# A change to a kernel

A Trainium2 kernel in Tile. Each change is traced through the code before it is run; then its result is given, and at the end why.

## The inputs

From the reference program:

~~~python
D_MODEL = 1024
BATCH = 1
SEQ = 512
DEPTH = 1
CHUNK = 64
HG_HEADS = 8
HG_DK = 64
HG_DV = 64
HG_WIDTH = HG_HEADS * HG_DK
CONV_WIDTH = 512
CONV_K = 3
N_BRANCH = 2
PEER_HEADS = 8
PEER_NKEYS = 128
PEER_N = PEER_NKEYS * PEER_NKEYS
PEER_QDIM = 256
PEER_HALF = PEER_QDIM // 2
PEER_TOPK = 16
PEER_BLOCK = 128
EPS = 1e-6
IN_SPLITS = [HG_WIDTH] * 4 + [CONV_WIDTH] * 3 + [N_BRANCH * D_MODEL]
IN_COLS = sum(IN_SPLITS)
GRID_W = 64
CTX_LEN = 256
N_MIXERS = 2
N_A_LAYERS = (DEPTH + N_MIXERS - 1) // N_MIXERS
N_B_LAYERS = DEPTH // N_MIXERS
POOL_WINDOWS = (2, 4, 8, 16)
POOL_GROUPS = 4
POOL_GROUP_DIM = D_MODEL // POOL_GROUPS
NA_HEADS = 16
NA_HEAD_DIM = D_MODEL // NA_HEADS
WIN_H = 8
WIN_W = 16
COL_BAND = 2 * WIN_W
D_FF = 2816
CONV_W = 3
ADA_CHUNKS = 6
NEG_INF = -1e30
_drawn_inputs = setup_inputs
def setup_inputs(seed=0):
    out = dict(first_inputs(seed))
    for name, value in second_inputs(seed + 1).items():
        if name != "x":
            out[name + "_2"] = value
    return out
def setup_inputs(seed=0):
    import zlib
    import numpy as np
    out = dict(_drawn_inputs(seed))
    spreads = {}
    factors = {'hg_lb_logits': 4.496,
     'hg_out_norm_g': 10.971,
     'norm_final_g': 2.747,
     'mix_pre_g_2': 10.828,
     'mix_post_g_2': 11.461,
     'ffn_pre_g_2': 2.702,
     'ffn_post_g_2': 11.958,
     'ffn_conv_b_2': 7.491,
     'norm_ffn_g': 3.525}
    for name, (base, spread) in spreads.items():
        noise = np.random.default_rng([zlib.crc32(name.encode()), seed]).standard_normal(out[name].shape)
        drawn = base * np.exp(spread * noise) if base else spread * noise
        out[name] = __import__('jax').numpy.asarray(drawn.astype(out[name].dtype))
    for name, factor in factors.items():
        out[name] = (out[name] * factor).astype(out[name].dtype)
    return out
~~~

## The kernel

This version passes the check below. Parts that the changes do not touch are left out, as marked.

~~~python
from contextlib import ExitStack
import concourse.bass as bass
import concourse.tile as tile
from concourse import mybir
from concourse._compat import with_exitstack
F32 = mybir.dt.float32
F32R = mybir.dt.float32r
F16 = mybir.dt.float16
U8 = mybir.dt.uint8
I32 = mybir.dt.int32
U32 = mybir.dt.uint32
AF = mybir.ActivationFunctionType
OP = mybir.AluOpType
AX = mybir.AxisListType
PSUM = bass.MemoryType.PSUM
DRAM = bass.MemoryType.DRAM
P = 128
T = 512
D = 1024
KC = D // P
NT = T // P
EPS = 1e-6
NEG = -3.0e38
NH = 8
NFF = 22
NCAND = 112
GRP = 8
WG = 4
WB = 8
SB = 32
RAW = 2
FINE = 3
TG = 128
ND = T - TG
NEARLY = 72
LAG = 4
LRB = 3
STEP = 4.0
RATE = (0.8, 1.0, 2.8)
DV = (0, 4, 4)
VEC = {}
# ... lines 42 to 50 left out
NVEC = _n
class Weights:
    def __init__(self, nc, pool, sources):
        self.nc, self.pool, self.src = nc, pool, sources
        self.raw, self.parts, self.used = [], [], 0
    def load(self, n):
        while len(self.raw) < min(n, len(self.src)):
            src, k, _ = self.src[len(self.raw)]
            raw = self.pool.tile([P, k, P], F32, name="wraw", tag="wraw", bufs=RAW)
            self.nc.sync.dma_start(raw, src)
            self.raw.append(raw)
    def split(self, n):
        nc = self.nc
        while len(self.parts) < min(n, len(self.src)):
            i = len(self.parts)
            self.load(i + 1)
            raw, (_, k, dv) = self.raw[i], self.src[i]
            hi = self.pool.tile([P, k, P], F32R, name="whi", tag="whi", bufs=FINE)
            nc.scalar.copy(hi, raw)
            lo = self.pool.tile([P, k, P], F32R, name="wlo", tag="wlo", bufs=FINE)
            for e, a, b in ((nc.gpsimd, 0, k - dv), (nc.vector, k - dv, k)):
                if a < b:
                    e.tensor_tensor(lo[:, a:b], raw[:, a:b], hi[:, a:b].bitcast(F32), OP.subtract)
            self.parts.append((hi, lo))
            self.raw[i] = None
            self.load(i + RAW)
    def get(self):
        self.split(self.used + 1)
        w = self.parts[self.used]
        self.parts[self.used] = None
        self.used += 1
        self.split(self.used + FINE - 1)
        return w
@with_exitstack
def block_kernel(ctx, tc, I, out, dbg=None):
    nc = tc.nc
    dbg = dbg or {}
    def dump(name, t):
        if name in dbg:
            nc.sync.dma_start(dbg[name], t)
    cst = ctx.enter_context(tc.tile_pool(name="cst", bufs=1))
    wp = ctx.enter_context(tc.tile_pool(name="wp", bufs=2))
    ps = ctx.enter_context(tc.tile_pool(name="ps", bufs=4, space=PSUM))
    dram = ctx.enter_context(tc.tile_pool(name="dram", bufs=1, space=DRAM))
    ctx.enter_context(tc.manual_schedule())
    HF, HQ, HV, HGATE, CB, CC, CH, GA = 4, 0, 8, 12, 16, 20, 24, 28
    order = [("f", 0), ("q", 0), ("v", 0), ("f", 1), ("q", 1), ("v", 1)]
    order += [(k, c) for c in (0, 1) for k in ("cc", "ch", "cb")]
    order += [("g", 0), ("g", 1)]
    order += [(k, c) for c in (2, 3) for k in ("f", "q", "v")]
    order += [(k, c) for c in (2, 3) for k in ("cc", "ch", "cb")]
    order += [("g", 2), ("g", 3)]
    base = {"f": HF, "q": HQ, "v": HV, "g": HGATE, "cb": CB, "cc": CC, "ch": CH}
    AHEAD = 2
    gates = [(m, b) for m in range(KC) for b in range(2)]
    seq = []
    def use(src, k=KC, dv=0):
        seq.append((src, k, dv))
    for k, c in order:
        use(I["w_in"][base[k] + c])
    for m, b in gates[:2 * AHEAD]:
        use(I["w_in"][GA + 8 * b + m])
    for m in range(KC):
        use(I["w_br"][m])
        for k, b in gates[2 * (m + AHEAD):2 * (m + AHEAD + 1)]:
            use(I["w_in"][GA + 8 * b + k])
    for m in range(KC):
        use(I["w_out"][m])
    for m in range(16):
        use(I["w_q"][m])
    for j in range(NEARLY):
        use(I["u"][j], dv=DV[0])
    for j in range(P + GRP):
        if NEARLY <= j < P:
            use(I["u"][j], dv=DV[2])
        if j >= GRP:
            use(I["v"][j // GRP - 1, j % GRP], dv=DV[2] if NEARLY <= j < P else DV[1])
        if j == P + 4:
            use(I["pool_w"][0])
    use(I["pool_w"][1])
    for f in range(NFF):
        for b in range(2):
            use(I["w_up"][f + NFF * b])
    for m in range(KC):
        for k in range(0, NFF, KC):
            n = min(KC, NFF - k)
            use(I["w_down"][m][:, k:k + n], n)
    W = Weights(nc, wp, seq)
    vec = cst.tile([P, NVEC], F32, name="vec")
    nc.sync.dma_start(vec, I["vecs"])
    xa = cst.tile([P, KC, T], F32, name="xa")
    for c in range(0, KC, 2):
        nc.sync.dma_start(xa[:, c:c + 2], I["xT"][:, c:c + 2])
    W.load(2)
    ident = cst.tile([P, P], F32, name="ident")
    nc.sync.dma_start(ident, I["ident"])
    iof = cst.tile([P, P], F32, name="iof")
    nc.sync.dma_start(iof, I["iota"])
    ones = cst.tile([P, P], F32, name="ones")
    nc.vector.memset(ones, 1.0)
    hones = cst.tile([P, P], F32, name="hones")
    nc.vector.memset(hones, 0.0)
    nc.vector.memset(hones[:64, :64], 1.0)
    nc.vector.memset(hones[64:, 64:], 1.0)
    hh = cst.tile([P, KC, T], F32R, name="hh")
    hl = cst.tile([P, KC, T], F32R, name="hl")
    h = (hh, hl)
    mods = cst.tile([P, 48], F32, name="mods")
    cs = cst.tile([P, 8], F32, name="cs")
    def V(name, i, n=1):
        o, w = VEC[name]
        return vec[:, o + i:o + i + n]
    def acc_tile(name="acc"):
        return ps.tile([P, T], F32, name=name, tag="acc", bufs=3)
    def aux_tile(name="aux", shape=None):
        return ps.tile(shape or [P, T], F32, name=name, tag="aux", bufs=5)
    def split(src, hi, lo, lo_engine=None):
        nc.scalar.copy(hi, src)
        (lo_engine or nc.vector).tensor_tensor(lo, src, hi.bitcast(F32), OP.subtract)
    def mm3(acc, w, wc, x, xc, n, first=True, last=True, t0=0):
        hi, lo = w
        xh, xl = x
        acc = acc[:, :T - t0]
        for k in range(n):
            nc.tensor.matmul(acc, hi[:, wc + k], xh[:, xc + k, t0:], start=first and k == 0, stop=False)
            nc.tensor.matmul(acc, hi[:, wc + k], xl[:, xc + k, t0:], start=False, stop=False)
            nc.tensor.matmul(acc, lo[:, wc + k], xh[:, xc + k, t0:], start=False,
                             stop=last and k == n - 1)
    def product(x, t0=0):
        w = W.get()
        acc = acc_tile()
        mm3(acc, w, 0, x, 0, KC, t0=t0)
        return acc
    def inv_root(ms, rc, r):
        nc.vector.reciprocal(rc, ms)
        nc.scalar.activation(r, rc, AF.Sqrt)
        nc.vector.scalar_tensor_tensor(rc, r, -0.5, r, op0=OP.mult, op1=OP.mult)
        nc.vector.tensor_tensor(rc, rc, ms, OP.mult)
        nc.vector.scalar_tensor_tensor(r, rc, 1.5, r, op0=OP.add, op1=OP.mult)
    def inv_rms_wide(ss, pool, n, ms):
        rc, r = [pool.tile([P, T], F32, name=k, tag="hn" + k, bufs=1) for k in ("rc", "r")]
        nc.vector.tensor_scalar(ms, ss, 1.0 / n, EPS, op0=OP.mult, op1=OP.add)
        inv_root(ms, rc, r)
        return r
    def tokens(ss):
        ms = cst.tile([P, NT], F32, name="ms", tag="ms", bufs=2)
        for t in range(NT):
            junk = cst.tile([P, P], F32, name="diag", tag="diag", bufs=1)
            nc.vector.scalar_tensor_tensor(junk, ss[:, t * P:(t + 1) * P], 1.0, ident, op0=OP.mult,
                                           op1=OP.mult, accum_out=ms[:, t:t + 1])
        nc.vector.tensor_scalar(ms, ms, 1.0 / D, EPS, op0=OP.mult, op1=OP.add)
        return ms
    def spread_tokens(r):
        d = cst.tile([P, NT, P], F32, name="rdiag", tag="rdiag", bufs=1)
        nc.vector.tensor_tensor(d, ident[:, None].to_broadcast([P, NT, P]),
                                r[:, :, None].to_broadcast([P, NT, P]), OP.mult)
        rb = aux_tile("rb")
        nc.tensor.matmul(rb, ones, d.rearrange("p n t -> p (n t)"), start=True, stop=True)
        return rb
    def inv_tokens(ms):
        rc = cst.tile([P, NT], F32, name="rc", tag="rc", bufs=2)
        r = cst.tile([P, NT], F32, name="rt", tag="rt", bufs=2)
        inv_root(ms, rc, r)
        return r
    def inv_rms(ss):
        return spread_tokens(inv_tokens(tokens(ss)))
    def raw_split(c, gain):
        nc.scalar.activation(hh[:, c], xa[:, c], AF.Copy, scale=gain)
        nc.vector.scalar_tensor_tensor(hl[:, c], xa[:, c], gain, hh[:, c].bitcast(F32),
                                       op0=OP.mult, op1=OP.subtract)
    def square(src, pool, scale=1.0, bufs=2):
        sq = pool.tile([P, T], F32, name="sq", tag="sq", bufs=bufs)
        nc.scalar.activation(sq, src, AF.Square, scale=scale)
        return sq
    def add_square(total, src, pool, first, scale=1.0):
        if first:
            nc.scalar.activation(total, src, AF.Square, scale=scale)
        else:
            nc.vector.tensor_tensor(total, total, square(src, pool, scale), OP.add)
    def over_features(sq, first=True, last=True, ss=None):
        ss = ss or aux_tile("ss")
        nc.tensor.matmul(ss, ones, sq, start=first, stop=last)
        return ss
    later = []
    def flush():
        todo = later[:]
        later.clear()
        for f in todo:
            f()
    with ExitStack() as st:
        pa = st.enter_context(tc.tile_pool(name="pa", bufs=1))
        yah = pa.tile([P, 4, T], F32R, name="yah")
        yal = pa.tile([P, 4, T], F32R, name="yal")
        ybh = pa.tile([P, 4, T], F32R, name="ybh")
        ybl = pa.tile([P, 4, T], F32R, name="ybl")
        r0 = pa.tile([P, T], F32, name="r0")
        lb = pa.tile([P, 4], F32, name="lb")
        lbm = pa.tile([P, 4], F32, name="lbm")
        le = pa.tile([P, 2, 4], F32, name="le")
        l0, l1 = V("lb0", 0, 4), V("lb1", 0, 4)
        nc.vector.tensor_tensor(lbm, l0, l1, OP.max)
        nc.vector.tensor_tensor(le[:, 0], l0, lbm, OP.subtract)
        nc.vector.tensor_tensor(le[:, 1], l1, lbm, OP.subtract)
        nc.scalar.activation(le, le, AF.Exp)
        nc.vector.tensor_tensor(lbm, le[:, 0], le[:, 1], OP.add)
        nc.vector.reciprocal(lbm, lbm)
        nc.vector.tensor_tensor(lb, le[:, 0], lbm, OP.mult)
        nc.vector.tensor_scalar(lbm, lb, -1.0, 1.0, op0=OP.mult, op1=OP.add)
        nc.scalar.activation(cs, V("c", 0, 8), AF.Sigmoid)
        nc.vector.tensor_tensor(cs, cs, V("c", 0, 8), OP.mult)
        masks = pa.tile([P, 8, P], U8, name="masks")
        with tc.tile_pool(name="pn", bufs=1) as pn:
            for c in range(KC):
                raw_split(c, V("norm_mix_g", c))
                if c == 1:
                    W.split(1)
            sq0 = pn.tile([P, T], F32, name="sq0")
            for c in range(KC):
                add_square(sq0, xa[:, c], pn, c == 0)
            mf = pn.tile([P, 8, P], F32, name="mf")
            nc.sync.dma_start(mf, I["masks"])
            nc.gpsimd.tensor_copy(masks, mf)
            acc0 = product(h)
            nc.scalar.copy(r0, inv_rms(over_features(sq0)))
        def ada():
            blocks = [(n, c) for n in range(12) for c in range(KC)]
            raws, ready = [], []
            def load():
                if len(raws) < len(blocks):
                    n, c = blocks[len(raws)]
                    raws.append(pa.tile([P, T], F32, name="araw", tag="araw", bufs=3))
                    nc.sync.dma_start(raws[-1], I["ada_w"][n][:, c])
            def columns(n, a):
                pt = aux_tile("pt", [P, 4, P])
                for k in range(4):
                    nc.tensor.transpose(pt[:, k], a[:, k * P:(k + 1) * P], ident)
                nc.vector.tensor_reduce(mods[:, 4 * n:4 * n + 4], pt, AX.X, OP.add)
            load()
            load()
            for i, (n, c) in enumerate(blocks):
                raw = raws[i]
                raws[i] = None
                if c == 0:
                    a = pa.tile([P, T], F32, name="aacc", tag="aacc", bufs=2)
                    nc.vector.tensor_scalar(a, raw, cs[:, c:c + 1], None, op0=OP.mult)
                else:
                    nc.vector.scalar_tensor_tensor(a, raw, cs[:, c:c + 1], a, op0=OP.mult, op1=OP.add)
                load()
                if c == 3 and ready:
                    later.append(ready.pop())
                if c == KC - 1:
                    ready.append(lambda n=n, a=a: columns(n, a))
                yield
            later.append(ready.pop())
        adas = ada()
        def adapt(n=2):
            for _ in range(n):
                next(adas, None)
        gt = {}
        def gate():
            m, b = gates.pop(0)
            acc = product(h)
            g = pa.tile([P, T], F32, name="gt", tag=f"gt{b}", bufs=AHEAD + 1)
            nc.vector.tensor_tensor(g, acc, r0, OP.mult)
            nc.scalar.activation(g, g, AF.Sigmoid)
            gt[m, b] = g
        with tc.tile_pool(name="ph", bufs=1) as ph:
            kps, prs = [], []
            for i in range(2):
                kp = ph.tile([P, 2, T], F32, name=f"kp{i}")
                nc.gpsimd.memset(kp[64:, 0], 0.0)
                nc.gpsimd.memset(kp[:64, 1], 0.0)
                pr = ph.tile([P, 2, 10, P], F32, name=f"pr{i}")
                nc.gpsimd.memset(pr[:, :, 0:4], 0.0)
                kps.append(kp)
                prs.append(pr)
            fs, qs, vs, gs, conv = {}, {}, {}, {}, {}
            def halves():
                return ((s, slice(64 * s, 64 * s + 64)) for s in range(2))
            def finish(kind, c, acc):
                def normed(name, bufs=2):
                    t = ph.tile([P, T], F32, name=name, tag=name, bufs=bufs)
                    nc.vector.tensor_tensor(t, acc, r0, OP.mult)
                    return t
                if kind == "f":
                    f = normed("f")
                    nc.scalar.activation(f, f, AF.Sigmoid)
                    nc.vector.tensor_scalar(f, f, lbm[:, c:c + 1], lb[:, c:c + 1],
                                            op0=OP.mult, op1=OP.add)
                    for s, q in halves():
                        nc.vector.tensor_scalar(kps[c % 2][q, s], f[q], -1.0, 1.0,
                                                op0=OP.mult, op1=OP.add)
                    fs[c] = f
                elif kind == "q":
                    qc = normed("qc")
                    sg = ph.tile([P, T], F32, name="sgq", tag="sg", bufs=1)
                    nc.scalar.activation(sg, qc, AF.Sigmoid)
                    nc.vector.scalar_tensor_tensor(qc, qc, 0.125, sg, op0=OP.mult, op1=OP.mult)
                    qs[c] = qc
                elif kind == "v":
                    vt = normed("vt", 1)
                    def turn():
                        pv = aux_tile("pv", [P, NT, P])
                        for t in range(NT):
                            nc.tensor.transpose(pv[:, t], vt[:, t * P:(t + 1) * P], ident)
                        v = ph.tile([P, NT, P], F32, name="v", tag="v", bufs=2)
                        nc.scalar.copy(v, pv)
                        vs[c] = v
                    later.append(turn)
                elif kind == "g":
                    g = normed("sgg")
                    sg = ph.tile([P, T], F32, name="sgg1", tag="sg", bufs=1)
                    nc.scalar.activation(sg, g, AF.Sigmoid)
                    nc.vector.tensor_tensor(g, g, sg, OP.mult)
                    gs[c] = g
                elif kind == "cc":
                    cc = normed("cc", 1)
                    nc.gpsimd.tensor_tensor(cc, cc, r0, OP.mult)
                    conv["cc"] = cc
                elif kind == "ch":
                    z = ph.tile([P, T + 2], F32, name="z", tag="z", bufs=1)
                    nc.gpsimd.memset(z[:, 0:2], 0.0)
                    nc.vector.tensor_tensor(z[:, 2:], acc, conv["cc"], OP.mult)
                    y = conv["cc"]
                    nc.vector.tensor_scalar(y, z[:, 0:T], V("conv_w", c), None, op0=OP.mult)
                    for i in (1, 2):
                        nc.vector.scalar_tensor_tensor(y, z[:, i:T + i], V("conv_w", 4 * i + c), y,
                                                       op0=OP.mult, op1=OP.add)
                    nc.gpsimd.tensor_tensor(y, y, r0, OP.mult)
                    conv["y"] = y
                elif kind == "cb":
                    y = conv["y"]
                    nc.vector.tensor_tensor(y, y, acc, OP.mult)
                    split(y, ybh[:, c], ybl[:, c], nc.gpsimd)
                    dump(f"yb{c}", y)
            idx = {(t, t): t for t in range(4)}
            idx.update({(1, 0): 4, (3, 2): 5, (2, 0): 6, (3, 0): 7, (2, 1): 8, (3, 1): 9})
            def hgrn(c):
                qc, tot, kp, pr = qs[c], fs[c], kps[c % 2], prs[c % 2]
                def scores(mi):
                    for s in range(2):
                        sc = aux_tile("sc", [P, NT, P])
                        for t in range(NT):
                            b = slice(t * P, (t + 1) * P)
                            nc.tensor.matmul(sc[:, t], kp[:, s, b], qc[:, b], start=True, stop=True)
                        nc.vector.copy_predicated(
                            pr[:, s, 0:4], masks[:, mi:mi + 1].to_broadcast([P, NT, P]), sc)
                def blocks(pairs, o):
                    for s in range(2):
                        sc = aux_tile("sc", [P, NT, P])
                        for i, (tb, sb) in enumerate(pairs):
                            nc.tensor.matmul(sc[:, i], kp[:, s, sb * P:(sb + 1) * P],
                                             qc[:, tb * P:(tb + 1) * P], start=True, stop=True)
                        nc.scalar.copy(pr[:, s, o:o + len(pairs)], sc[:, :len(pairs)])
                scores(7)
                nc.vector.tensor_tensor(qc, qc, tot, OP.mult)
                yield
                for li in range(9):
                    m = 1 << li
                    if li < 7:
                        scores(li)
                    elif li == 7:
                        blocks([(1, 0), (3, 2)], 4)
                    else:
                        blocks([(2, 0), (3, 0), (2, 1), (3, 1)], 6)
                        yield
                        break
                    nb = T // (2 * m)
                    tv = tot.rearrange("p (b two) -> p b two", two=2)
                    qv = qc.rearrange("p (b two m) -> p b two m", two=2, m=m)
                    nc.vector.tensor_tensor(qv[:, :, 1], qv[:, :, 1],
                                            tv[:, :, 0:1].to_broadcast([P, nb, m]), OP.mult)
                    for s, q in halves():
                        kv = kp[q, s].rearrange("p (b two m) -> p b two m", two=2, m=m)
                        nc.gpsimd.tensor_tensor(kv[:, :, 0], kv[:, :, 0],
                                                tv[q, :, 1:2].to_broadcast([64, nb, m]), OP.mult)
                    tot = ph.tile([P, nb], F32, name="tot", tag=f"tot{li}", bufs=2)
                    nc.vector.tensor_tensor(tot, tv[:, :, 0], tv[:, :, 1], OP.mult)
                    yield
                po = aux_tile("po")
                for s, q in halves():
                    for t in range(NT):
                        for sb in range(t + 1):
                            nc.tensor.matmul(po[q, t * P:(t + 1) * P], vs[c][:, sb, q],
                                             pr[:, s, idx[t, sb]], start=sb == 0, stop=sb == t)
                osq = ph.tile([P, T], F32, name="osq", tag="osq", bufs=1)
                nc.scalar.activation(osq, po, AF.Square)
                yield
                pss = aux_tile("pss")
                nc.tensor.matmul(pss, hones, osq, start=True, stop=True)
                r = inv_rms_wide(pss, ph, 64, osq)
                yield
                nc.vector.scalar_tensor_tensor(r, po, V("hg_out_norm_g", c), r, op0=OP.mult, op1=OP.mult)
                nc.vector.tensor_tensor(r, r, gs[c], OP.mult)
                dump(f"ya{c}", r)
                split(r, yah[:, c], yal[:, c], nc.gpsimd)
            gens, queue, ready = [], list(range(4)), set()
            def advance():
                for g in gens[:]:
                    if next(g, "end") == "end":
                        gens.remove(g)
                if queue and queue[0] in ready and len(gens) < 2:
                    gens.append(hgrn(queue.pop(0)))
            for i, (kind, c) in enumerate(order):
                acc = product(h) if i else acc0
                flush()
                finish(kind, c, acc)
                advance()
                if i > 3:
                    adapt()
                if kind == "v":
                    ready.add(c)
            flush()
            while gens or queue:
                if len(gates) > 2 * (KC - AHEAD):
                    gate()
                    adapt()
                advance()
        with tc.tile_pool(name="pm", bufs=1) as pm:
            mh = pm.tile([P, KC, T], F32R, name="mh")
            ml = pm.tile([P, KC, T], F32R, name="ml")
            while len(gates) > 2 * (KC - AHEAD):
                gate()
                adapt()
            def merge(m, pa_, pb_):
                a, b = gt[m, 0], gt[m, 1]
                nc.vector.tensor_tensor(a, pa_, a, OP.mult)
                nc.vector.tensor_tensor(b, pb_, b, OP.mult)
                nc.gpsimd.tensor_tensor(a, a, b, OP.add)
                def halve():
                    split(a, mh[:, m], ml[:, m])
                if m < KC - 1:
                    later.append(halve)
                else:
                    halve()
            for m in range(KC):
# ... lines 487 to 490 left out
                mm3(pb_, w, 4, (ybh, ybl), 0, 4)
                flush()
                merge(m, pa_, pb_)
                adapt()
# ... lines 495 to 500 left out
            sq1 = pm.tile([P, T], F32, name="sq1")
# ... lines 502 to 512 left out
            r1 = cst.tile([P, T], F32, name="r1", tag="r1", bufs=1)
# ... lines 514 to 517 left out
    def col(name):
        return cst.tile([P, KC], F32, name=name)
    def mod(i):
        return mods[:, 8 * i:8 * i + 8]
    gs1, gp1, gs2, gp2 = col("gs1"), col("gp1"), col("gs2"), col("gp2")
    for t, i, n in ((gs1, 1, "mix_pre_g"), (gs2, 4, "ffn_pre_g")):
        nc.gpsimd.tensor_scalar(t, mod(i), 1.0, None, op0=OP.add)
        nc.gpsimd.tensor_tensor(t, t, V(n, 0, 8), OP.mult)
    for t, i, n in ((gp1, 2, "mix_post_g"), (gp2, 5, "ffn_post_g")):
        nc.gpsimd.tensor_tensor(t, mod(i), V(n, 0, 8), OP.mult)
    nc.gpsimd.tensor_tensor(gs1, gs1, V("norm_final_g", 0, 8), OP.mult)
    nc.gpsimd.tensor_tensor(gp1, gp1, V("pool_scale", 0, 8), OP.mult)
    wdr = dram.tile([ND // SB, P, P, SB], F32, name="wdr")
    gdr = dram.tile([NEARLY, P, ND], F32, name="gdr")
# ... lines 532 to 534 left out
    def top16(jobs):
        for v, ix, s in jobs:
            nc.vector.max(v[:, 0:8], s)
        for v, ix, s in jobs:
            nc.vector.max_index(ix[:, 0:8], v[:, 0:8], s)
        for v, ix, s in jobs:
            nc.vector.match_replace(s, v[:, 0:8], s, NEG)
        for v, ix, s in jobs:
            nc.vector.max(v[:, 8:16], s)
        for v, ix, s in jobs:
            nc.vector.max_index(ix[:, 8:16], v[:, 8:16], s)
    with ExitStack() as mixing:
        pb = mixing.enter_context(tc.tile_pool(name="pb", bufs=1))
        ht = pb.tile([P, KC, P], F32, name="ht")
        act = pb.tile([P, P], F32, name="act")
        gg = pb.tile([P, P], F32, name="gg")
        iu = pb.tile([P, P], I32, name="iu")
        ot = pb.tile([P, D], F32, name="ot")
        nc.gpsimd.memset(ot, 0.0)
        pe = mixing.enter_context(tc.tile_pool(name="pe", bufs=1))
        st2 = ExitStack()
        pt_ = st2.enter_context(tc.tile_pool(name="pt", bufs=1))
        tops = [pt_.tile([P, 16, 16], F32, name=f"tv{t}") for t in range(NT)]
        topi = [pt_.tile([P, 16, 16], U32, name=f"ti{t}") for t in range(NT)]
        iot = pt_.tile([P, P, WB], F16, name="iot")
        iot16 = pt_.tile([P, 16, 16], F16, name="iot16")
        with tc.tile_pool(name="pq", bufs=1) as pq:
            keys = pq.tile([P, 16, P], F32, name="keys")
            nc.sync.dma_start(keys, I["keys"])
            hs = []
            for c in range(KC):
                hs.append(pq.tile([P, T], F32, name=f"h{c}"))
            def rows_of_h():
                for b in range(2):
                    pht = aux_tile("pht", [P, 4, P])
                    for k in range(4):
                        nc.tensor.transpose(pht[:, k], hs[4 * b + k][:, :P], ident)
                    nc.scalar.copy(ht[:, 4 * b:4 * b + 4], pht)
                nc.vector.tensor_copy(iot, iof[:, :, None].to_broadcast([P, P, WB]))
                nc.vector.tensor_copy(iot16, iof[:, :16, None].to_broadcast([P, 16, 16]))
            for m in range(16):
                acc = q0[m] if m < 2 else product(h)
                flush()
                q = pq.tile([P, T], F32, name="q", tag="q", bufs=2)
                if m < KC:
                    nc.vector.tensor_tensor(q, acc, r1, OP.mult)
                    nc.vector.scalar_tensor_tensor(hs[m], xa[:, m], V("norm_ffn_g", m), r1,
                                                   op0=OP.mult, op1=OP.mult)
                else:
                    nc.scalar.copy(q, acc)
                if m == KC - 1:
                    for c in range(KC):
                        split(hs[c], hh[:, c], hl[:, c], nc.gpsimd if c % 2 else nc.vector)
                    later.append(rows_of_h)
                def score(m=m, q=q):
                    psc = aux_tile("psc", [P, NT, P])
                    for t in range(NT):
                        nc.tensor.matmul(psc[:, t], q[:, t * P:(t + 1) * P], keys[:, m],
                                         start=True, stop=True)
                    s = pq.tile([P, NT, P], F32, name="s", tag="s", bufs=3)
                    nc.scalar.copy(s, psc)
                    top16([(tops[t][:, m], topi[t][:, m], s[:, t]) for t in range(NT)])
                later.append(score)
            flush()
        rows, fetched = [], [0]
        def fetch():
# ... lines 601 to 616 left out
            if n < 2 * P:
                b, k = divmod(n, P)
                x = pe.tile([P, D], F32, name="rows", tag="rows", bufs=LAG)[:TG]
# ... lines 620 to 624 left out
        def fetches(rate):
            credit[0] += rate if chosen else 0
            while credit[0] >= 1 and fetched[0] < 2 * P + LAG:
                credit[0] -= 1
                fetch()
        def product1():
            acc = product(h, TG)
            g = pe.tile([P, ND], F32, name="ga", tag="ga", bufs=4)
            nc.scalar.activation(g, acc[:, :ND], AF.Gelu)
            return g
        def route(pool):
            def sb(name, shape, dt=F32, bufs=1):
                return pool.tile(shape, dt, name=name, tag=name, bufs=bufs)
# ... lines 638 to 706 left out
                def turn(four=four, ft=ft):
                    pt = aux_tile("pt", [P, 4, P])
                    for i in range(4):
                        nc.tensor.transpose(pt[:, i], four[:, i], ident)
                    nc.scalar.copy(ft, pt)
                    fts[t] = ft
# ... lines 713 to 715 left out
            def grid(t):
# ... lines 717 to 732 left out
                for u in range(max(0, TG - t * P), P, WB):
                    if u % SB == 0:
                        stage = sb("stage", [P, P, SB], F32, 2)
                    def row(i):
                        return ft[:, i, None, u:u + WB].to_broadcast([P, P, WB])
                    L = sb("L", [P, P, WB], F16, LRB)
                    R = sb("R", [P, P, WB], F16, LRB)
# ... lines 740 to 749 left out
        def spill(j):
            g = product1()
            nc.scalar.dma_start(gdr[j], g)
        with tc.tile_pool(name="pr", bufs=1) as pr_:
            pick, lay, fts = route(pr_)
            turns, spare = [pick, lay], 0.0
            for j in range(NEARLY - GRP):
# ... lines 757 to 768 left out
                ROUTED = j if not turns else 0
# ... lines 770 to 776 left out
        W_ = T + 16
        pu = mixing.enter_context(tc.tile_pool(name="pu", bufs=1))
        us = []
        for c in range(KC):
            u = pu.tile([P, W_], F32, name=f"u{c}")
# ... lines 782 to 784 left out
        sq2 = pu.tile([P, T], F32, name="sq2")
        sq3 = pu.tile([P, T], F32, name="sq3")
        shh = pu.tile([P, KC, 2], F32R, name="shh")
        shl = pu.tile([P, KC, 2], F32R, name="shl")
        zc = pu.tile([P, KC], F32, name="zc")
        st3 = ExitStack()
        pd = st3.enter_context(tc.tile_pool(name="pd", bufs=1))
        NG = P // GRP
        wts, hid, loaded = {}, {}, {}
        def load_early(j):
            if j < NEARLY:
                loaded[j] = pe.tile([P, ND], F32, name="gr", tag="ga", bufs=4)
                nc.sync.dma_start(loaded[j], gdr[j])
        def load_gates(g):
            if g < P // WG:
                wts[g] = pd.tile([P, ND // SB, WG, SB], F32, name="wt", tag="wt", bufs=2)
                nc.sync.dma_start(wts[g], wdr[:, :, WG * g:WG * g + WG].rearrange("b i j t -> i b j t"))
        def hidden(j, a):
            av = a.rearrange("p (b t) -> p b t", t=SB)
            nc.vector.tensor_tensor(av, av, wts[j // WG][:, :, j % WG], OP.mult)
            xh = pd.tile([P, ND], F32R, name="xh", tag="xh", bufs=2 * GRP)
            xl = pd.tile([P, ND], F32R, name="xl", tag="xl", bufs=2 * GRP)
            split(a, xh, xl)
            hid[j] = xh, xl
        def product2(g, m):
            vh, vl = W.get()
            po = aux_tile("po2")[:, :ND]
            for i in range(GRP):
                xh, xl = hid[GRP * g + i]
                nc.tensor.matmul(po, vh[:, i], xh, start=i == 0, stop=False)
                nc.tensor.matmul(po, vh[:, i], xl, start=False, stop=False)
                nc.tensor.matmul(po, vl[:, i], xh, start=False, stop=i == GRP - 1)
            return po
        z = {}
        def mixed(g, w, o):
            for m in range(2):
                c = 2 * g + m
                z[c] = acc_tile() if g < 2 else aux_tile()
                mm3(z[c], w, o + 2 * m, h, 2 * g, 2)
                if g < 2:
                    nc.scalar.copy(us[c][:, 8:8 + T], z[c])
        def shifted(g, w, o):
            for m in range(2):
                c = 2 * g + m
                for k in range(2):
                    for n, (a, b) in enumerate(((w[0], shh), (w[0], shl), (w[1], shh))):
                        nc.tensor.matmul(zp[:, 2 * c:2 * c + 2], a[:, o + 2 * m + k], b[:, 2 * g + k],
                                         start=k == 0 and n == 0, stop=k == 1 and n == 2)
        def done(m):
            if m < KC - 1:
                raw_split(m, gs1[:, m:m + 1])
            add_square(sq2, xa[:, m], pu, m == 0)
            add_square(sq3, xa[:, m], pu, m == 0, V("norm_final_g", m))
            if m == KC - 1:
                raw_split(m, gs1[:, m:m + 1])
        load_gates(0)
        load_early(0)
        load_early(1)
        for j in range(P + GRP):
            g, q = divmod(j, GRP)
            a = None
            if j < GRP:
                spill(NEARLY - GRP + j)
            if j < P:
                load_early(j + 2)
                if j % WG == 1:
                    load_gates(j // WG + 1)
                a = loaded.pop(j) if j < NEARLY else product1()
                if j >= GRP:
                    fetches(RATE[1 + (j >= NEARLY)])
            if g:
                po = product2(g - 1, q)
                flush()
            if a is not None:
                hidden(j, a)
            if g:
                nc.vector.tensor_tensor(xa[:, q, TG:], po, xa[:, q, TG:], OP.add)
                if g == NG:
                    done(q)
                    if q == 0:
                        split(mod(0)[:, :, None].to_broadcast([P, KC, 2]), shh, shl)
                    elif q == 4:
                        zp = aux_tile("zp")
# ... lines 868 to 871 left out
            if j == P - 1:
                while fetched[0] < 2 * P + LAG:
                    fetch()
                for b in range(2):
                    pot = aux_tile("pot", [P, 4, P])
                    for c in range(4):
                        nc.tensor.transpose(pot[:, c, :TG], ot[:TG, (4 * b + c) * P:(4 * b + c + 1) * P],
                                            ident[:TG, :TG])
                    nc.vector.tensor_tensor(xa[:, 4 * b:4 * b + 4, :TG], pot[:, :, :TG],
                                            xa[:, 4 * b:4 * b + 4, :TG], OP.add)
        flush()
        st3.close()
        dump("x2", xa)
        p2 = mixing.enter_context(tc.tile_pool(name="p2", bufs=1))
        rf = p2.tile([P, T], F32, name="rf")
        r3 = p2.tile([P, T], F32, name="r3")
        with tc.tile_pool(name="pp", bufs=1) as pp:
            edge = pp.tile([P, 4, 2, 8], F32, name="edge")
            nc.sync.dma_start(edge, I["edge"])
            yp = pp.tile([P, KC, T], F32, name="yp")
            w = W.get()
            shifted(2, w, 0)
            shifted(3, w, 4)
            nc.scalar.copy(zc, zp.rearrange("p (c two) -> p c two", two=2)[:, :KC, 0])
            ss2, ss3 = over_features(sq2), over_features(sq3)
            mixed(3, w, 4)
            ms, ms3 = tokens(ss2), tokens(ss3)
            m3 = p2.tile([P, NT], F32, name="m3")
# ... lines 900 to 905 left out
            def normed_u(g):
                for c in (2 * g, 2 * g + 1):
                    uu = us[c][:, 8:8 + T]
                    nc.vector.tensor_tensor(uu, uu if c < 4 else z[c], r3, OP.mult)
                    nc.scalar.activation(uu, uu, AF.Identity, bias=zc[:, c:c + 1])
            sums = {}
            def window(g, e):
                w = 2 << g
                for c in (2 * g, 2 * g + 1):
                    s, n, h_ = us[c], W_, 1
                    while h_ < w:
                        n -= h_
                        s2 = pp.tile([P, W_], F32, name="s2", tag=f"s{h_}{c % 2}", bufs=2)
# ... lines 919 to 923 left out
                    sums[c] = s
            def centred(g, first=False, last=False):
                w = 2 << g
                o = 8 - w // 2
                for k in range(2):
                    c = 2 * g + k
                    uu = us[c][:, 8:8 + T]
                    nc.vector.scalar_tensor_tensor(uu, sums[c][:, o:o + T], 1.0 / w, uu,
                                                   op0=OP.mult, op1=OP.subtract)
                    over_features(square(uu, pp, V("pool_scale", c), 4), first and k == 0, last and k == 1, ssy)
                    nc.scalar.activation(yp[:, c], uu, AF.Copy, scale=gp1[:, c:c + 1])
            def x_final(c):
                nc.vector.scalar_tensor_tensor(xa[:, c], xa[:, c], V("norm_final_g", c), rf,
                                               op0=OP.mult, op1=OP.mult)
# ... lines 938 to 951 left out
            ry = p2.tile([P, T], F32, name="ry")
# ... lines 953 to 972 left out
    with ExitStack() as st:
        pz = st.enter_context(tc.tile_pool(name="pz", bufs=1))
        ah = pz.tile([P, NFF, T], F32R, name="ah")
        al = pz.tile([P, NFF, T], F32R, name="al")
        with tc.tile_pool(name="pf", bufs=1) as pf:
            us2 = {}
            def scaled(c):
                us2[c] = pf.tile([P, T], F32, name="u2", tag="u2", bufs=3)
                nc.vector.scalar_tensor_tensor(us2[c], xa[:, c], gs2[:, c:c + 1], r,
                                               op0=OP.mult, op1=OP.mult)
                nc.scalar.activation(hh[:, c], us2[c], AF.Identity, bias=mod(3)[:, c:c + 1])
# ... lines 984 to 989 left out
            for f in range(NFF):
                hv = []
                for b in range(2):
                    i = f + NFF * b
                    acc = product(h)
                    hb = pf.tile([P, T], F32, name="hf", tag=f"hf{b}", bufs=2)
# ... lines 996 to 1007 left out
        with tc.tile_pool(name="pg", bufs=1) as pg:
            fo = pg.tile([P, KC, T], F32, name="fo")
            sqf = pg.tile([P, T], F32, name="sqf")
# ... lines 1011 to 1020 left out
            rg = pg.tile([P, T], F32, name="rg")
# ... lines 1022 to 1027 left out
def _layout(x):
    import numpy as np
    f = lambda n: np.asarray(x[n])
    def cols(a):
        return a.reshape(-1, P).T
    def tiles(w):
        k, m = w.shape
        return w.reshape(k // P, P, m // P, P).transpose(2, 1, 0, 3)
# ... lines 1036 to 1044 left out
    a = {
# ... lines 1046 to 1053 left out
        "w_in": tiles(f("w_in")[0]),
# ... lines 1055 to 1067 left out
        "iota": np.tile(np.arange(P, dtype=np.float32), (P, 1)),
        "masks": np.stack(masks, axis=1).astype(np.float32),
        "edge": np.tile(np.stack([np.stack([e[:8], e[-8:]]) for e in edge])[None], (P, 1, 1, 1)),
    }
    return {n: np.ascontiguousarray(v) for n, v in a.items()}
def kernel(**inputs):
# ... lines 1074 to 1078 left out
    I = {n: nc.dram_tensor("in_" + n, a.shape, mybir.dt.from_np(a.dtype), kind="ExternalInput").ap()
         for n, a in arrays.items()}
    out = nc.dram_tensor("out", (P, KC, T), F32, kind="ExternalOutput").ap()
# ... lines 1082 to 1087 left out
~~~

## The check

Each version is built for the chip and then run in the instruction-level simulator with its race detector on. The run must end, and the outputs must be finite and agree with the reference within bounds. A version can fail by a data race, a semaphore race, a deadlock, NaN or inf, wrong values, a read of memory that it has not written, or a refusal by the build. The simulator fills memory that was never written with NaN and refuses most reads of bytes that still belong to an earlier tile. Tile gives a tile its slot at its first write; tiles of one tag take their slots in the order in which the code first writes them, while other ready work may be reordered; a deadlock over slots is found when the kernel is built. The race detector takes semaphore waits and drains, with what follows from them, as order. Queue order serves between TensorE's matmuls and transposes, except in the row-tile case below; on another engine it does not order a compute instruction's write after an earlier compute instruction's read, whatever the distance. It also counts as data races, when nothing orders them, two engines on one PSUM bank and 32-partition quadrant, reads included; two matmuls from different row tiles of one tiling mode into one bank and quadrant; and two Pool instructions in which different Q7 cores both read or both write the same 16 partitions, the cores being counted from each operand's start partition. A wait on an engine's compute instruction covers its earlier compute instructions. Most reads of SBUF or PSUM bytes last written under another tensor's name are refused, padding included.

## Change 1, to the kernel above

~~~diff
--- before.py
+++ after.py
@@ -101,7 +101,7 @@
     order += [(k, c) for c in (2, 3) for k in ("cc", "ch", "cb")]
     order += [("g", 2), ("g", 3)]
     base = {"f": HF, "q": HQ, "v": HV, "g": HGATE, "cb": CB, "cc": CC, "ch": CH}
-    AHEAD = 2
+    AHEAD = 3
     gates = [(m, b) for m in range(KC) for b in range(2)]
     seq = []
     def use(src, k=KC, dv=0):
@@ -144,14 +144,14 @@
     W.load(2)
     ident = cst.tile([P, P], F32, name="ident")
     nc.sync.dma_start(ident, I["ident"])
-    iof = cst.tile([P, P], F32, name="iof")
-    nc.sync.dma_start(iof, I["iota"])
     ones = cst.tile([P, P], F32, name="ones")
     nc.vector.memset(ones, 1.0)
     hones = cst.tile([P, P], F32, name="hones")
     nc.vector.memset(hones, 0.0)
     nc.vector.memset(hones[:64, :64], 1.0)
     nc.vector.memset(hones[64:, 64:], 1.0)
+    eye64 = cst.tile([P, 64], F32, name="eye64")
+    nc.vector.tensor_tensor(eye64, ident[:, :64], ident[:, 64:], OP.add)
     hh = cst.tile([P, KC, T], F32R, name="hh")
     hl = cst.tile([P, KC, T], F32R, name="hl")
     h = (hh, hl)
@@ -187,29 +187,27 @@
         nc.vector.scalar_tensor_tensor(rc, r, -0.5, r, op0=OP.mult, op1=OP.mult)
         nc.vector.tensor_tensor(rc, rc, ms, OP.mult)
         nc.vector.scalar_tensor_tensor(r, rc, 1.5, r, op0=OP.add, op1=OP.mult)
-    def inv_rms_wide(ss, pool, n, ms):
-        rc, r = [pool.tile([P, T], F32, name=k, tag="hn" + k, bufs=1) for k in ("rc", "r")]
-        nc.vector.tensor_scalar(ms, ss, 1.0 / n, EPS, op0=OP.mult, op1=OP.add)
-        inv_root(ms, rc, r)
-        return r
-    def tokens(ss):
-        ms = cst.tile([P, NT], F32, name="ms", tag="ms", bufs=2)
-        for t in range(NT):
-            junk = cst.tile([P, P], F32, name="diag", tag="diag", bufs=1)
-            nc.vector.scalar_tensor_tensor(junk, ss[:, t * P:(t + 1) * P], 1.0, ident, op0=OP.mult,
+    def tokens(ss, n=D, w=P):
+        eye = ident if w == P else eye64
+        ms = cst.tile([P, T // w], F32, name="ms", tag=f"ms{w}", bufs=2)
+        for t in range(T // w):
+            junk = cst.tile([P, w], F32, name="diag", tag="diag", bufs=1)
+            nc.vector.scalar_tensor_tensor(junk, ss[:, t * w:(t + 1) * w], 1.0, eye, op0=OP.mult,
                                            op1=OP.mult, accum_out=ms[:, t:t + 1])
-        nc.vector.tensor_scalar(ms, ms, 1.0 / D, EPS, op0=OP.mult, op1=OP.add)
+        nc.vector.tensor_scalar(ms, ms, 1.0 / n, EPS, op0=OP.mult, op1=OP.add)
         return ms
-    def spread_tokens(r):
-        d = cst.tile([P, NT, P], F32, name="rdiag", tag="rdiag", bufs=1)
-        nc.vector.tensor_tensor(d, ident[:, None].to_broadcast([P, NT, P]),
-                                r[:, :, None].to_broadcast([P, NT, P]), OP.mult)
+    def spread_tokens(r, w=P):
+        n, eye = T // w, ident if w == P else eye64
+        d = cst.tile([P, n, w], F32, name="rdiag", tag="rdiag", bufs=1)
+        nc.vector.tensor_tensor(d, eye[:, None].to_broadcast([P, n, w]),
+                                r[:, :, None].to_broadcast([P, n, w]), OP.mult)
         rb = aux_tile("rb")
-        nc.tensor.matmul(rb, ones, d.rearrange("p n t -> p (n t)"), start=True, stop=True)
+        nc.tensor.matmul(rb, ones if w == P else hones, d.rearrange("p n t -> p (n t)"),
+                         start=True, stop=True)
         return rb
     def inv_tokens(ms):
-        rc = cst.tile([P, NT], F32, name="rc", tag="rc", bufs=2)
-        r = cst.tile([P, NT], F32, name="rt", tag="rt", bufs=2)
+        rc, r = [cst.tile(list(ms.shape), F32, name=k, tag=f"{k}{ms.shape[1]}", bufs=2)
+                 for k in ("rc", "rt")]
         inv_root(ms, rc, r)
         return r
     def inv_rms(ss):
@@ -438,10 +436,14 @@
                 yield
                 pss = aux_tile("pss")
                 nc.tensor.matmul(pss, hones, osq, start=True, stop=True)
-                r = inv_rms_wide(pss, ph, 64, osq)
+                ms = tokens(pss, 64, 64)
                 yield
-                nc.vector.scalar_tensor_tensor(r, po, V("hg_out_norm_g", c), r, op0=OP.mult, op1=OP.mult)
-                nc.vector.tensor_tensor(r, r, gs[c], OP.mult)
+                rb = spread_tokens(inv_tokens(ms), 64)
+                nc.vector.scalar_tensor_tensor(gs[c], po, V("hg_out_norm_g", c), gs[c],
+                                               op0=OP.mult, op1=OP.mult)
+                yield
+                r = gs[c]
+                nc.vector.tensor_tensor(r, r, rb, OP.mult)
                 dump(f"ya{c}", r)
                 split(r, yah[:, c], yal[:, c], nc.gpsimd)
             gens, queue, ready = [], list(range(4)), set()
@@ -559,6 +561,8 @@
         iot = pt_.tile([P, P, WB], F16, name="iot")
         iot16 = pt_.tile([P, 16, 16], F16, name="iot16")
         with tc.tile_pool(name="pq", bufs=1) as pq:
+            iof = pq.tile([P, P], F32, name="iof")
+            nc.sync.dma_start(iof, I["iota"])
             keys = pq.tile([P, 16, P], F32, name="keys")
             nc.sync.dma_start(keys, I["keys"])
             hs = []
~~~

### Trace

**Step 1, the hunks.**
- `AHEAD` 2 to 3: alters `seq`, the two `2 * (KC - AHEAD)` bounds, and `bufs=AHEAD + 1` of tags `gt0`, `gt1` in `pa`.
- `iof` leaves `cst`, and `eye64` [P, 64] enters it.
- `inv_rms_wide` goes, with tags `hnrc`, `hnr`. `tokens`, `spread_tokens` and `inv_tokens` take a width; tags become `ms128`/`ms64`, `rc4`/`rc8`, `rt4`/`rt8`. `diag` and `rdiag` stay shared.
- The `hgrn` tail goes through narrow statistics, gains PSUM tile `rb` and one `yield`, and works in place on `gs[c]`.
- `iof` and its DMA enter `pq`.

**Step 2, weight order.** Does the order of `W.get()` still match `seq`? `gates[:2 * AHEAD]` now lists six gate weights after the 28 of `order`. Sixteen gates are held, and `while len(gates) > 2 * (KC - AHEAD)` stops at 10, so six are taken before `merge`, whichever of the two loops takes them. Next `seq` lists `w_br[0]`, then gates 6 and 7 (m = 3). At m = 4 it lists gates 14 and 15; at m = 5 to 7 the slice is empty. The calls to `gate()` in the merge loop are left out (lines 495 to 500). The printed sides agree.

**Step 3, slots of `gt`.** Can a gate wait for a slot that is freed only after it? Before m = 0, tiles 0, 1, 2 are live. After `merge(0)` the deferred `halve` still reads `gt[0, 0]` until `flush()` at m = 1. If gate 3 comes after `merge(0)`, tiles 0 to 3 are live: four, and `bufs` is 4. After `merge(1)`, 1 to 4 are live, since `flush()` ran `halve` of 0 before that merge. The count holds through m = 4, so the slots suffice.

**Step 4, adaptation trips.** Six passes now call `gate()` with `adapt()` before `merge`, where four did. The later calls are partly left out, so whether all 96 blocks are drawn there cannot be totalled. Nothing printed ties the draw to the old value.

**Step 5, space.** `pa` grows by two tags × one slot × 2048 B = 4096 B. `ph` loses `hnrc` and `hnr`, 2 × 2048 = 4096 B. `cst` changes by −512 (`iof`), +256 (`eye64`), and +192 (`ms64`, `rc8`, `rt8`, two slots of 32 B each): −64 B. So the stretch with `pa` and `ph` together ends 64 B smaller. With `pm` in place of `ph`, the net is +4032 B. `ph` holds `kp` 8 KiB, `pr` 20, and `f`, `qc`, `sgg`, `v` 4 each, with 2 each for `sg`, `vt`, `cc`, `z`, `osq`, and about 4 for `tot`: near 58 KiB. The printed `pm` tiles are 32 for `mh`, `ml` and 2 for `sq1`; its other tiles are left out. The margin is wide. In `pq` the net is +448 B on a smaller stretch. No shortage appears.

**Step 6, `eye64`.** Who writes it, and is it what the users need? `ident` is filled by its DMA two lines above, and `tensor_tensor(eye64, ident[:, :64], ident[:, 64:], OP.add)` gives 1 where column = p mod 64. Both inputs start at partition 0, as the Trainium skill's Vector engine page asks of two SBUF inputs. The DVE waits for a DMA that depends on nothing the DVE does later, so there is no cycle.

**Step 7, `tokens(pss, 64, 64)`.** `pss[p, t]` is the sum over p's own 64-partition half, by `hones`. For block t = 0 the accumulator takes `pss[p, 0:64] * eye64`, which is `pss[p, p % 64]`; t = 4 gives token 256 + p % 64; t = 7 gives 448 + p % 64. All eight columns of `ms` [P, 8] are written before `tensor_scalar` reads them, with 1/64 and EPS as the removed function had. The junk tile [P, 64] fits the `diag` slot, sized to 512 B by the earlier [P, 128] use. Only one tensor operand is in PSUM.

**Step 8, spreading back.** `d` is [P, 8, 64] = 512 columns, the same 2 KiB as [P, 4, 128]. `d[p, n, j] = eye64[p, j] * r[p, n]`. With `hones` stationary, output row q, column 64n + j, sums over q's half and meets only p = 64s + j, giving `r[64s + j, n]`: the inverse root of token 64n + j in head s. One bank, 512 fp32, `start=True, stop=True`. Values equal those of the wide form, in rounding only a different path.

**Step 9, statistic tiles.** `inv_tokens` takes `list(ms.shape)`, [128, 8] or [128, 4], tagged by width. So a width-8 tile never shares slots with width-4 ones, and `inv_root` writes `rc` before `r`, each before its read.

**Step 10, generator trips.** Does `gs[c]` exist at its first read? Generator 0 is appended at i = 3, takes its first trip at i = 4, `po` at trip 11 (i = 14), `tokens` at 15, and reads `gs[0]` at trip 13, i = 16. "g" 0 is i = 12. Generator 1 starts its trips at i = 7, reads at i = 19; "g" 1 is i = 13. Generator 2 is appended at i = 17, the trip where generator 0 ends, and reads in the while loop, past i = 26. Generator 3 starts at i = 21. The extra yield delays no start: `v` 2 is ready only after i = 16, and `v` 3 only after i = 19.

**Step 11, `sgg` slots.** `gs[2]` at i = 26 needs a slot of two. Its former holder `gs[0]` is last read by `split` at i = 17, and `gs[1]` at i = 20. Freed beforehand in code order.

**Step 12, PSUM.** Aux has five slots. `po` lives trips 11 to 13, as before; `rb` now lives 13 to 14. Generators run three trips apart, so the older one's `rb` is read, earlier in the same `advance()`, before the younger one's `po` is written. Between the yields only short-lived `sc`, `pss`, `pt` or `pv` join. At most three or four are live, so no slot cycle forms. `rb` is read by `tensor_tensor(r, r, rb, OP.mult)` with one PSUM operand, and the product with `po` likewise has one. Each tile owns a bank, and Tile orders matmul and reader.

**Step 13, in-place work.** `gs[c]` is multiplied twice on the DVE, then `split` reads it on ScalarE and GpSimd. All is SBUF for GpSimd, and the dependencies lie on one tile, so Tile emits the waits. `osq` is no longer overwritten, so one write after a read by the matmul disappears.

**Step 14, `iof` in `pq`.** Is it read outside the pool's life? `rows_of_h` is queued at m = 7 and runs at `flush()` of m = 8, inside `pq`. Its DMA is emitted before, and `keys` follows on the same queue under like conditions; the readers of the older bytes come earlier in code. `route` is partly left out; the printed part reads `ft` and no `iof`.

**Step 15, forecast.** Nothing found leads to a failure. The riskiest new access is the matmul of `rdiag` with `hones`; `d[p, n, j]` with `eye64` and the block form of `hones` close it. The remaining risk is in unprinted uses of `iof`, removed names or gate scheduling. The version should pass.

Verdict before the run: it passes the check (chance of passing: 85 in 100).

### Result

The version deadlocked.

~~~text
DeadlockException: Deadlock detected!
Tile araw_2437 (needed by I-2438, InstDMACopy from kernel.py::280) is waiting for a slot of tag 'araw' (without tag= or offset=, a tile's tag is its name) of pool 'pa' (bufs=3); all of that tag's slots are held by araw_2367, araw_2370, araw_2434.
Tile aacc_2432 (needed by I-2433, InstTensorScalarPtr from kernel.py::293) is waiting for a slot of tag 'aacc' (without tag= or offset=, a tile's tag is its name) of pool 'pa' (bufs=2); all of that tag's slots are held by aacc_1884, aacc_2148.
If the tiles on a line above must be live at the same time, raise bufs= for their tag or give some of them another tag.
  line 1086, in kernel: with tile.TileContext(nc) as tc:
~~~

## Trying a fix

The message names `aacc` (`bufs=2`): `aacc_2432` waits while `aacc_1884` and `aacc_2148` hold both slots. A sum is freed by `columns`, which `ada()` puts in `later` at c == 3 of the next n, and only `flush()` emits it. The `order` loop draws 24 × 2 = 48 blocks, n = 0 to 5. The gate passes of `while gens or queue` draw two each and never flush. Draw 52 queues `columns` of 5; draw 57 opens n = 7 while sums 5 and 6 are live. Four gates stopped at draw 56; six, from `AHEAD = 3`, reach 60. `araw_2437` is the consequence: the stalled multiply I-2433 never releases its raw block. A repair must flush between draws 52 and 57. A flush after each `gate()` does so without more slots; the twin loop before `merge` has the same slip.

~~~diff
--- before.py
+++ after.py
@@ -467,4 +467,5 @@
                 if len(gates) > 2 * (KC - AHEAD):
                     gate()
+                    flush()
                     adapt()
                 advance()
@@ -474,4 +475,5 @@
             while len(gates) > 2 * (KC - AHEAD):
                 gate()
+                flush()
                 adapt()
             def merge(m, pa_, pb_):
~~~

The third gate pass now emits `columns` of 5 before draw 57. Draw 60 queues `columns` of 6, which the flush at m = 0 emits before draw 65. The early flush adds one short-lived `pt` beside `po` and `rb` of generator 2, within five aux slots, and no SBUF. The remaining risk is the pace of draws in the left-out part of the merge loop, or a left-out use of `iof`; both look small. Chance of passing: 84 in 100.

The patched version passed the check.

The run confirms that a flush between draws 52 and 57 lifts the deadlock; the patched version was not run on a chip. The patch cures the fault, keeps `AHEAD = 3` and both slot counts, and gives up no printed part. The second `flush()` is unproven: all six gates fall in the first loop. "`rb` of generator 2" is false: at the third pass's flush only `po` is live, and `rb` comes in the later `advance()`. "A repair must flush between draws 52 and 57" is too strict: by the same count a third `aacc` slot would hold sums 5, 6 and 7 until the flush at m = 0, at the price of 2 KiB per partition; that was not run.

## Why change 1 failed

The deciding rule is that a slot is freed only after its tile's last reader, and under `tc.manual_schedule()`, where each engine keeps the written order, a deferred reader counts only from where it is emitted. It comes from the message, which names the slots' holders, together with `later.append(ready.pop())` in the code. Before the change these lines were protected by the count alone: four gates ended exactly at the last block of n = 6, and the printed `flush()` before `merge` came before n = 7 began.

On a chip. The build stops while the instructions are being ordered, so no program exists and nothing reaches a chip.

The trace in hindsight. Step 4 went wrong. It counted that "Six passes now call `gate()` with `adapt()` before `merge`, where four did", then closed with "Nothing printed ties the draw to the old value." It asked only whether all 96 blocks are drawn, not what two extra gate passes without a flush do to `aacc`.

Everything needed is printed: `tag="aacc", bufs=2`, `if c == 3 and ready:` with `later.append(ready.pop())`, and both while loops without `flush()`.

Step 3 tested the `gt` slots this way; no step did so for `aacc` or `araw`. Step 12 counted `pt` as short-lived PSUM without asking when the lambda that writes it runs. Step 15 named the `rdiag` matmul as the riskiest access; the deadlock does not bear on it. Step 6 misplaces the DMA of `ident`, which stands eight lines above the `tensor_tensor` and not two; nothing rests on that.

To carry over. When a change adds passes to a loop that advances a generator, count the generator's tiles against `bufs` between the points where its deferred readers are actually emitted, and check that such a point comes before the generator needs one tile more than `bufs`.
